# A change to a kernel

A Trainium2 kernel in Tile. Each change is traced through the code before it is run; then its result is given, and at the end why.

## The inputs

From the reference program:

~~~python
D_MODEL = 1024
BATCH = 1
SEQ = 512
DEPTH = 2
DEC_BATCH = 8
DEC_SEQ = 8
PAST_LEN = 4096
PAGE_SIZE = 128
MIX_W = D_MODEL
ATTN_W = MIX_W // 2
HEAD_DIM = 64
N_HEADS = ATTN_W // HEAD_DIM
N_KV_HEADS = 2
GROUP = N_HEADS // N_KV_HEADS
KV_W = N_KV_HEADS * HEAD_DIM
LRU_W = MIX_W - ATTN_W
N_LRU_BLOCKS = 8
LRU_BLOCK = LRU_W // N_LRU_BLOCKS
CONV_WIDTH = 4
RG_C = 8.0
WINDOW = 128
Q_BLOCK = 128
D_FF = ((8 * D_MODEL // 3 + 127) // 128) * 128
N_MOD = 9
FFN_RES = 0.5
IN_COLS = ATTN_W + 2 * KV_W + 2 * LRU_W
SPLITS = (ATTN_W, ATTN_W + KV_W, ATTN_W + 2 * KV_W, ATTN_W + 2 * KV_W + LRU_W)
RMS_EPS = 1e-6
NEG_INF = -1e30
kernel_name = 'hymba_rglru_swa_sink_alibi_macaron_adaln_step'
_drawn_inputs = setup_inputs
def setup_inputs(seed: int = 0) -> dict:
    key = jax.random.key(seed)
    ks = list(jax.random.split(key, 40))
    def nrm(shape, scale):
        return jax.random.normal(ks.pop(), shape, jnp.float32) * scale
    u = jax.random.uniform(ks.pop(), (DEPTH, LRU_W), jnp.float32, minval=0.9, maxval=0.999)
    a_base = u ** (1.0 / RG_C)
    lru_lambda = jnp.log(a_base) - jnp.log1p(-a_base)
    return {
        'x_prompt': nrm((BATCH, SEQ, D_MODEL), 1.0),
        'x_sample': nrm((DEC_BATCH, DEC_SEQ, D_MODEL), 1.0),
        'cache_k': nrm((DEPTH, DEC_BATCH, WINDOW, N_KV_HEADS, HEAD_DIM), 1.0),
        'cache_v': nrm((DEPTH, DEC_BATCH, WINDOW, N_KV_HEADS, HEAD_DIM), 1.0),
        'state_conv': nrm((DEPTH, DEC_BATCH, CONV_WIDTH - 1, LRU_W), 1.0),
        'state_lru': nrm((DEPTH, DEC_BATCH, LRU_W), 0.5),
        'c_prompt': nrm((BATCH, D_MODEL), 1.0),
        'c_sample': nrm((DEC_BATCH, D_MODEL), 1.0),
        'w_ada': nrm((DEPTH, D_MODEL, N_MOD * D_MODEL), 0.02),
        'b_ada': nrm((DEPTH, N_MOD * D_MODEL), 0.02),
        'w1_gate': nrm((DEPTH, D_MODEL, D_FF), D_MODEL ** -0.5),
        'w1_up': nrm((DEPTH, D_MODEL, D_FF), D_MODEL ** -0.5),
        'w1_down': nrm((DEPTH, D_FF, D_MODEL), D_FF ** -0.5),
        'w_in': nrm((DEPTH, D_MODEL, IN_COLS), D_MODEL ** -0.5),
        'q_gain': 1.0 + nrm((DEPTH, HEAD_DIM), 0.05),
        'k_gain': 1.0 + nrm((DEPTH, HEAD_DIM), 0.05),
        'sinks': nrm((DEPTH, N_HEADS), 0.5),
        'conv_w': nrm((DEPTH, CONV_WIDTH, LRU_W), CONV_WIDTH ** -0.5),
        'conv_b': nrm((DEPTH, LRU_W), 0.02),
        'w_rg': nrm((DEPTH, N_LRU_BLOCKS, LRU_BLOCK, LRU_BLOCK), LRU_BLOCK ** -0.5),
        'b_rg': nrm((DEPTH, LRU_W), 0.02),
        'w_ig': nrm((DEPTH, N_LRU_BLOCKS, LRU_BLOCK, LRU_BLOCK), LRU_BLOCK ** -0.5),
        'b_ig': nrm((DEPTH, LRU_W), 0.02),
        'lru_lambda': lru_lambda,
        'beta_attn': 1.0 + nrm((DEPTH, ATTN_W), 0.05),
        'beta_lru': 1.0 + nrm((DEPTH, LRU_W), 0.05),
        'w_out': nrm((DEPTH, MIX_W, D_MODEL), MIX_W ** -0.5),
        'w2_gate': nrm((DEPTH, D_MODEL, D_FF), D_MODEL ** -0.5),
        'w2_up': nrm((DEPTH, D_MODEL, D_FF), D_MODEL ** -0.5),
        'w2_down': nrm((DEPTH, D_FF, D_MODEL), D_FF ** -0.5),
    }
def setup_inputs(seed=0):
    import zlib
    import numpy as np
    out = dict(_drawn_inputs(seed))
    spreads = {}
    factors = {'q_gain': 4.65,
     'b_rg': 8.0,
     'b_ig': 7.903,
     'beta_attn': 2.945,
     'beta_lru': 3.219,
     'sinks': 3.888}
    for name, (base, spread) in spreads.items():
        noise = np.random.default_rng([zlib.crc32(name.encode()), seed]).standard_normal(out[name].shape)
        drawn = base * np.exp(spread * noise) if base else spread * noise
        out[name] = __import__('jax').numpy.asarray(drawn.astype(out[name].dtype))
    for name, factor in factors.items():
        out[name] = (out[name] * factor).astype(out[name].dtype)
    return out
~~~

## The kernel

This version passes the check below. Parts that the changes do not touch are left out, as marked.

~~~python
from contextlib import ExitStack
import numpy as np
import concourse.bass as bass
import concourse.bacc as bacc
import concourse.tile as tile
from concourse import mybir
from concourse.bass_utils import run_bass_kernel_spmd
from concourse.masks import make_identity
F32 = mybir.dt.float32
F32R = mybir.dt.float32r
I32 = mybir.dt.int32
AF = mybir.ActivationFunctionType
ALU = mybir.AluOpType
AX = mybir.AxisListType
PSUM = bass.MemoryType.PSUM
P = 128
D = 1024
KT = D // P
SEQ = 512
DEPTH = 2
NB = 8
TS = 8
NS = NB * TS
NT = NS + SEQ
HALF = NT // 2
DFF = 2816
FT = DFF // P
GROUPS = ((4, 4, 4, 2, 4, 4), (2, 4, 4, 4, 4, 4))
NA = (1, 4)
START = 8
ADA0 = 3
PLAIN = ((2, 1), (1, 1))
LATE = (0, 0)
T3POOL = True
ADA_AT = (0, 3, 6, 9)
HD = 64
NH = 8
NKV = 2
G = 4
W = 128
LW = 512
LC = LW // P
QB = SEQ // W
CW = 4
EPS = 1e-6
NSEQ = 1 + NB
NEG = -1e33
MAGIC = 0x5F3759DF
SLOT = 608
STEPS = (1, 4)
PEND = ((1, 3), 0)
MA1 = (0, 2)
CF = (19, 2, 2, 1, 1, 2, 1, 1, 0, 3, 2, 0, 1, 1, 0, 0, 1, 0, 2, 1, 0, 0, 1, 1, 1, 1, 1, 0, 0, 1, 1, 0, 1, 1, 1, 0, 1, 0, 2, 0, 0, 3, 1, 0, 0, 1, 2, 0)
WCUT = (2, 2)
HEAD = 2
HOLDW = True
E1, E2, E3 = True, ((2, 4), (0, 2), (0, 1), ()), 6
GATE0 = 0
SCAN = 22
LAG = 2
ROWS = [NS] + [P] * QB
COLS = [0] + [NS + n * W for n in range(QB)]
POOLK = ((2, 5, 7), (6, 7), (1, 6))
ACCP = ((), (), ())
MERGEP = (0, 1, 2)
SMUL = (0, 1)
TURN = (0, 1)
ATC = (0, 0)
QMUL = (0, 1, 0, 1)
KVC = (0, 1)
GELU_C = 0.7978845608028654
GELU_A = (0.044715 * GELU_C) ** 0.5
R_CW, R_CB, R_BR, R_BI, R_LAM, R_BL, R_SL, R_SC, R_BA, R_QG = 0, 8, 10, 12, 14, 16, 18, 34, 82, 84
NR = 86
def slope(h):
    return 2.0 ** (-8.0 * (h + 1) / NH)
def dist_tables():
    i = np.arange(W)[:, None]
    j = np.arange(2 * W)[None, :]
    d = W + i - j
    prompt = np.where((d >= 0) & (d <= W), -d, NEG).astype(np.float32)
    rows = np.arange(P)
    b4, g, t = rows // 32, rows // 8 % 4, rows % 8
    sample = np.full((2, P, W + NS), NEG, np.float32)
    j = np.arange(W)[None, :]
    d = W + t[:, None] - j
    near = np.where(d <= W, -d, NEG)
    cb, cj = np.arange(NS) // TS, np.arange(NS) % TS
    slopes = np.zeros((P, NKV + G), np.float32)
    slopes[:, NKV:] = np.where(g[:, None] == np.arange(G), 0.0, NEG)
    for bq in range(2):
        sample[bq, :, :W] = near
        own = (cb[None, :] == (4 * bq + b4)[:, None]) & (cj[None, :] <= t[:, None])
        sample[bq, :, W:] = np.where(own, -(t[:, None] - cj[None, :]), NEG)
    for kv in range(NKV):
        slopes[:, kv] = [-slope(kv * G + x) for x in g]
    qscale = np.zeros((P, G), np.float32)
    for kv in range(NKV):
        for x in range(G):
            qscale[kv * HD:(kv + 1) * HD, x] = HD ** -0.5 / slope(kv * G + x)
    return prompt, sample, slopes, qscale
class Norm:
    def __init__(self, net, srcs, width, out, pooled=()):
        self.net, self.srcs, self.width, self.out, self.mm, self.pooled = net, srcs, width, out, net.mm, pooled
    def add(self, i, bank=None):
        net, nc = self.net, self.net.nc
        if i == 0:
            self.acc = net.t("acc", [P, HALF])
            nc.scalar.activation(self.acc, self.srcs[0], AF.Square)
            return
        sq = net.t("sq", [P, HALF]) if bank is None else bank[:, :HALF]
        nc.scalar.activation(sq, self.srcs[i], AF.Square)
        r = (nc.gpsimd if i in self.pooled else nc.vector).tensor_tensor(self.acc, self.acc, sq, ALU.add)
        return None if i in self.pooled else r
    def reduce(self):
        net, nc, q = self.net, self.net.nc, 96
        self.rep = net.ps("nrm")
        for c in range(3):
            self.mm(self.rep[:q, HALF + c:HALF + c + 1], self.acc[:, c * q:(c + 1) * q], net.ones[:, 0:1], start=True, stop=True)
        var = net.t("tiny", [P, 16])
        nc.vector.tensor_scalar(var[:q, :3], self.rep[:q, HALF:HALF + 3], 1.0 / self.width, EPS, ALU.mult, ALU.add)
        y = net.newton(var[:q, :3], (q, 3))
        self.dgs = []
        for c in range(3):
            dg = net.t("diag", [P, P])[:, :q]
            nc.scalar.mul(dg[:q, :], net.ident[:q, :q], y[:, c:c + 1])
            self.dgs.append(dg)
    def finish(self):
        net, q = self.net, 96
        for c, dg in enumerate(self.dgs):
            self.mm(self.rep[:, c * q:(c + 1) * q], net.ones[:q, :], dg[:q, :], start=True, stop=True)
        self.out(self.rep)
class Net:
    def __init__(self, tc, ctx, I, O):
        self.tc, self.nc, self.I, self.O = tc, tc.nc, I, O
        self.cp = ctx.enter_context(tc.tile_pool(name="cp", bufs=1))
        self.sp = ctx.enter_context(tc.tile_pool(name="sp", bufs=1))
        self.pp = ctx.enter_context(tc.tile_pool(name="pp", bufs=1, space=PSUM))
        self.n = self.adan = 0
        self.flip = 0
        self.last = self.room = self.tail = self.hold = self.parts = None
        self.done = {}
        self.now, self.cur, self.queue, self.ended = 0, None, [], []
    BUFS = {"t": 14, "u": 12, "P": 4, "pT": 3, "raw": 4, "wh": 4, "wl": 4, "hn": 4, "sq": 2, "acc": 2, "nt": 3, "mod": 2,
            "tiny": 8, "blk": 1, "diag": 3, "kv0": 1, "pack": 1, "sm": 16, "qs": 1}
    BANKS = {"mm": 3, "sc": 2, "tp": 1, "pv": 1, "nrm": 1}
    def t(self, tag, shape, dt=F32):
        self.n += 1
        return self.sp.tile(shape, dt, tag=tag, name=f"{tag}_{self.n}", bufs=self.BUFS[tag])
    def slot(self, shape, dt=F32, tag="t"):
        n = 1
        for s in shape[1:]:
            n *= s
        tl = self.t(tag, [P, {"t": SLOT, "u": NT}.get(tag, 512)], dt)
        v = tl[:shape[0], :n]
        if len(shape) == 3:
            v = v.rearrange("p (a b) -> p a b", b=shape[2])
        return v
    def ps(self, tag="mm"):
        self.n += 1
        return self.pp.tile([P, 512], F32, tag=tag, name=f"ps_{tag}_{self.n}", bufs=self.BANKS[tag])
    def const(self, name, shape, dt=F32):
        return self.cp.tile(shape, dt, name=name, tag=name)
    def order(self, first, second):
        self.tc.add_manual_dep(second.ins, first.ins.name, mybir.DependencyInfo(
            mybir.DependencyClass.NoSync, mybir.DependencyReason.DATA), reason="order")
    def pin(self, r):
        if self.last is not None:
            self.tc.add_manual_dep(r.ins, self.last, mybir.DependencyInfo(
                mybir.DependencyClass.NoSync, mybir.DependencyReason.DATA), reason="order")
        self.last = r.ins.name
        return r
    def mm(self, *a, **k):
        return self.pin(self.nc.tensor.matmul(*a, **k))
    def tr(self, *a, **k):
        return self.pin(self.nc.tensor.transpose(*a, **k))
    def copy(self, out, in_):
        self.flip ^= 1
        if self.flip:
            self.nc.vector.tensor_copy(out, in_)
        else:
            self.nc.scalar.copy(out, in_)
    def split(self, hi, lo, src, pool=False):
        a = self.nc.scalar.copy(hi, src)
        b = (self.nc.gpsimd if pool else self.nc.vector).tensor_tensor(lo, src, hi.bitcast(F32), ALU.subtract)
        if self.hold:
            self.order(self.hold[0], a)
            if not pool:
                self.order(self.hold[1], b)
        return a, b
    def mm3(self, out, ws, xs, pin=False, mid=None):
        n = len(ws)
        mm = self.mm if pin else self.nc.tensor.matmul
        for k, ((wh, wl), (xh, xl)) in enumerate(zip(ws, xs)):
            if mid and k == n // 2:
                mid()
            mm(out, wh, xh, start=(k == 0), stop=False)
            mm(out, wh, xl, start=False, stop=False)
            mm(out, wl, xh, start=False, stop=(k == n - 1))
    def prod(self, out, w, x, start, stop):
        self.mm(out, w[0], x[0], start=start, stop=False)
        self.mm(out, w[0], x[1], start=False, stop=False)
        self.mm(out, w[1], x[0], start=False, stop=stop)
    def open_w(self, srcs):
        ws = []
        for tag, src in zip("ttur", srcs):
            w = []
            if tag == "r":
                raw = self.t("raw", [P, 2, 2, 4, P], F32R)
            for kh in range(2):
                hi, lo = [raw[:, kh, i] if tag == "r" else self.slot([P, 4, P], F32R, tag) for i in range(2)]
                self.split(hi, lo, src[:, 4 * kh:4 * kh + 4, :], True)
                w += [(hi[:, k, :], lo[:, k, :]) for k in range(4)]
            ws.append(w)
        return ws
    def open_ffn(self, l, ws):
        raws = self.load_pair(l, ws, 0)
        return self.open_w([r[:, :, j * P:(j + 1) * P] for j in range(2) for r in raws])
    def open_mixer(self, l):
        raws = [self.win(l, 768 + ch * 256) for ch in range(2)]
        return self.open_w([r[:, :, j * P:(j + 1) * P] for r in raws for j in range(2)])
# ... lines 222 to 237 left out
        nc, I = self.nc, self.I
# ... lines 239 to 251 left out
        pst = self.ps("tp")
# ... lines 253 to 260 left out
        pb = self.ps("tp")
# ... lines 262 to 264 left out
    def first_load(self, l, q):
        out = []
        for s in range(2):
            c0 = s * D + q * 256
            pieces = []
            for k, n in [(0, KT)] if q in (0, 3) else [(k, 2) for k in range(0, KT, 2)]:
                raw = self.t("raw", [P, 2048]).rearrange("p (k c) -> p k c", c=256) if n == KT else \
                    self.slot([P, 2, 256], tag="tu"[s])
                self.nc.sync.dma_start(raw, self.I["w_ada"][l].rearrange("(k p) f -> p k f", p=P)[:, k:k + n, c0:c0 + 256])
                pieces += [raw[:, i, :] for i in range(n)]
            out.append(pieces)
        return out
    def ada_first(self, l, loads):
        nc = self.nc
        mod = self.mods[l]
        for q, raws in enumerate(loads):
# ... lines 281 to 289 left out
            tp = self.ps("tp")
            self.tr(tp[:, :P], ev[:, :P], self.ident)
            out = mod[:, :16, :].rearrange("p (a r) s -> p a r s", a=2)[:, :, 2 * q:2 * q + 2, :]
            nc.vector.tensor_tensor(
                out, tp[:, :P].rearrange("p (a r s) -> p a r s", a=2, s=32)[:, :, :, :NSEQ],
                self.badaT[:, l, :16].rearrange("p (a r) -> p a r", a=2)[:, :, 2 * q:2 * q + 2].unsqueeze(3)
                .to_broadcast([P, 2, 2, NSEQ]), ALU.add)
            sc = mod[:, 8 + 2 * q:10 + 2 * q, :]
            nc.vector.tensor_scalar(sc, sc, 1.0, None, ALU.add)
            yield
    def load_x(self):
        nc, I = self.nc, self.I
        self.xT = self.const("xT", [P, KT, NT])
        self.ss = self.t("tiny", [P, 16])[:, :5]
        nc.gpsimd.memset(self.ss, 1.0)
        for t in range(5):
            rows, col = (NS, 0) if t == 0 else (P, NS + (t - 1) * P)
            xr = self.t("wl", [P, D]) if t == 0 else self.t("hn", [P, 4, NT]).rearrange("p a b -> p (a b)")[:, :D]
            src = I["x_sample"].rearrange("b t d -> (b t) d") if t == 0 else I["x_prompt"][0, (t - 1) * P:t * P, :]
            nc.sync.dma_start(xr[:rows, :], src)
            sq = self.t("wh", [P, D])
            nc.scalar.activation(sq[:rows, :], xr[:rows, :], AF.Square, accum_out=self.ss[:rows, t:t + 1])
            for kh in range(2):
                pt = self.ps(("mm", "sc")[kh])
                for k in range(4):
                    self.tr(pt[:, k * P:k * P + rows], xr[:rows, (kh * 4 + k) * P:(kh * 4 + k + 1) * P],
                                        self.ident[:rows, :rows])
                self.copy(self.xT[:, kh * 4:kh * 4 + 4, col:col + rows],
                          pt.rearrange("p (k c) -> p k c", c=P)[:, :, :rows])
    def first_norm(self):
        nc = self.nc
        nc.vector.tensor_scalar(self.ss, self.ss, 1.0 / D, EPS, ALU.mult, ALU.add)
        y = self.newton(self.ss, (P, 5))
        reps = [self.ps(tag) for tag in ("tp", "nrm")]
        for t in range(5):
            r = ROWS[t]
            dg = self.t("diag", [P, P])
            if t % 2:
                nc.scalar.mul(dg[:r, :r], self.ident[:r, :r], y[:r, t:t + 1])
            else:
                nc.vector.tensor_scalar(dg[:r, :r], self.ident[:r, :r], y[:r, t:t + 1], None, ALU.mult)
            for h in range(2):
                c0, c1 = max(COLS[t], h * HALF), min(COLS[t] + r, (h + 1) * HALF)
                if c0 < c1:
                    self.mm(reps[h][:, c0 - h * HALF:c1 - h * HALF], self.ones[:r, :], dg[:r, c0 - COLS[t]:c1 - COLS[t]],
                            start=True, stop=True)
        self.reps = []
        for ps in reps:
            self.reps.append(self.t("sq", [P, HALF]))
            nc.scalar.copy(self.reps[-1], ps[:, :HALF])
    def params(self):
        nc, I = self.nc, self.I
        R = self.slot([P, SLOT])[:NR, :LW]
        nc.gpsimd.memset(R, 0.0)
        q = nc.sync
        for r, nm in ((R_CB, "conv_b"), (R_BR, "b_rg"), (R_BI, "b_ig"), (R_LAM, "lru_lambda"), (R_BL, "beta_lru")):
            q.dma_start(R[r:r + DEPTH, :], I[nm])
        q.dma_start(R[R_CW:R_CW + 8, :], I["conv_w"].rearrange("l t w -> (l t) w"))
        q.dma_start(R[R_SL:R_SL + 2 * NB, :], I["state_lru"].rearrange("l b w -> (l b) w"))
        q.dma_start(R[R_SC:R_SC + 6 * NB, :], I["state_conv"].rearrange("l b t w -> (l b t) w"))
        for kv in range(NKV):
            q.dma_start(R[R_BA:R_BA + DEPTH, :].rearrange("p (g k d) -> p g k d", k=NKV, d=HD)[:, :, kv, :],
                        I["beta_attn"].rearrange("p (k g d) -> p k g d", g=G, d=HD)[:, kv])
            q.dma_start(R[R_QG:R_QG + DEPTH, kv * HD:(kv + 1) * HD], I["q_gain"])
        self.PT = self.const("PT", [P, LC, NR])
        ptp = self.ps("tp")
        for c in range(LC):
            nc.tensor.transpose(ptp[:, c * NR:(c + 1) * NR], R[:, c * P:(c + 1) * P], self.ident[:NR, :NR])
        nc.vector.tensor_copy(self.PT, ptp[:, :LC * NR].rearrange("p (c r) -> p c r", r=NR))
        lam = self.PT[:, :, R_LAM:R_LAM + DEPTH]
        def c8(name):
            return self.const(name, [P, LC, DEPTH])
        y, s, s2, acc, mx = c8("sy"), c8("ss"), c8("ss2"), c8("sacc"), c8("smx")
        nc.vector.scalar_tensor_tensor(y, lam, -1.0, lam, ALU.mult, ALU.min)
        nc.scalar.activation(y, y, AF.Exp)
# ... lines 365 to 384 left out
        self.kg = self.const("kg", [P, DEPTH, HD])
# ... lines 386 to 408 left out
    def ada_steps(self, l, first=0):
# ... lines 410 to 413 left out
        for cg in range(first, 5):
# ... lines 415 to 428 left out
            tp = self.ps("tp")
# ... lines 430 to 432 left out
            nc.vector.tensor_tensor(
                mod[:, k0:k0 + kn, :].rearrange("p (j i) s -> p i j s", i=nt),
                tp[:, :nt * P].rearrange("p (i j s) -> p i j s", j=4, s=32)[:, :, :, :NSEQ],
                self.badaT[:, l, k0:k0 + kn].rearrange("p (j i) -> p i j", i=nt).unsqueeze(3).to_broadcast([P, nt, 4, NSEQ]),
                ALU.add)
            if cg in (0, 2, 3):
                a = mod[:, k0 + (0 if cg == 2 else 8):k0 + (8 if cg == 2 else 16), :]
                nc.vector.tensor_scalar(a, a, 1.0, None, ALU.add)
            else:
                a = mod[:, k0:k0 + 8, :]
                nc.vector.tensor_scalar(a, a, 0.5, None, ALU.mult)
            yield
    def ada(self, n):
        for _ in range(n):
            if next(self.adaq, "end") == "end":
                return
            self.adan += 1
    def newton(self, var, shape):
        nc = self.nc
        y = self.t("tiny", [P, 16])
        t = self.t("tiny", [P, 16])
        r, c = shape
        y, t = y[:r, :c], t[:r, :c]
        nc.vector.tensor_scalar(t.bitcast(I32), var.bitcast(I32), 1, None, ALU.logical_shift_right)
        nc.vector.tensor_scalar(y.bitcast(I32), t.bitcast(I32), -1, MAGIC, ALU.mult, ALU.add)
        for _ in range(3):
            nc.vector.tensor_tensor(t, y, y, ALU.mult)
            nc.vector.scalar_tensor_tensor(t, t, -0.5, var, ALU.mult, ALU.mult)
            nc.vector.scalar_tensor_tensor(y, t, 1.5, y, ALU.add, ALU.mult)
        return y
    def new_hn(self):
        hi = [self.t("hn", [P, 4, NT], F32R) for _ in range(2)]
        lo = [self.t("hn", [P, 4, NT], F32R) for _ in range(2)]
        return hi, lo
    def modulate(self, hn, h, mod, s0, rep, kb=4, ks=range(KT), pooled=(), banks=None):
        nc = self.nc
        hi, lo = hn
        c0 = h * HALF
        p0 = NS if h == 0 else 0
        turn = [0]
        def mid(k=None):
            if banks is None or k in pooled:
                return self.t("nt", [P, HALF])
            turn[0] += 1
            return self.ps(banks[turn[0] % len(banks)])[:, :HALF]
        for k in ks:
            if h == 0 and k % kb == 0:
                t = mid()[:, :kb * NS].rearrange("p (k c) -> p k c", c=NS)
                nc.vector.tensor_tensor(t, self.xT[:, k:k + kb, :NS], rep[:, :NS].unsqueeze(1).to_broadcast([P, kb, NS]), ALU.mult)
                t4 = t.rearrange("p k (b i) -> p k b i", i=TS)
                for base, op in ((s0 + 8, ALU.mult), (s0, ALU.add)):
                    nc.vector.tensor_tensor(t4, t4, mod[:, base + k:base + k + kb, 1:].unsqueeze(3).to_broadcast([P, kb, NB, TS]), op)
                kk = k % 4
                self.split(hi[k // 4][:, kk:kk + kb, :NS], lo[k // 4][:, kk:kk + kb, :NS], t)
# ... lines 487 to 498 left out
    def xparts(self, hn, c0, n):
        return [(hn[0][k // 4][:, k % 4, c0:c0 + n], hn[1][k // 4][:, k % 4, c0:c0 + n]) for k in range(KT)]
    def update(self, m, h, ps, mod, g0):
        nc = self.nc
        c0 = h * HALF
        p0 = NS if h == 0 else 0
        if h == 0:
            tmp = ps[:, :NS].rearrange("p (b i) -> p b i", i=TS)
            nc.vector.tensor_tensor(tmp, tmp, mod[:, g0 + m, 1:].unsqueeze(2).to_broadcast([P, NB, TS]), ALU.mult)
            xs = self.xT[:, m, :NS].rearrange("p (b i) -> p b i", i=TS)
            nc.vector.tensor_tensor(xs, xs, tmp, ALU.add)
        xp = self.xT[:, m, c0 + p0:c0 + HALF]
        self.done[m, h] = ps
        self.upd = nc.vector.scalar_tensor_tensor(xp, ps[:, p0:HALF], mod[:, g0 + m, 0:1], xp, ALU.mult, ALU.add)
    def wsplit(self, src, shape, pool=False):
        hi = self.t("wh", [P, 1024], F32R)
        lo = self.t("wl", [P, 1024], F32R)
        a, b = shape
        hi = hi[:, :a * b].rearrange("p (a b) -> p a b", b=b)
        lo = lo[:, :a * b].rearrange("p (a b) -> p a b", b=b)
        n = WCUT[bool(pool)]
        for i in range(n):
            p = slice(i * a // n, (i + 1) * a // n)
            self.split(hi[:, p], lo[:, p], src[:, p], pool)
        return hi, lo
    def load_pair(self, l, ws, f0):
        raws = []
        for w in ws:
            raw = self.t("raw", [P, 2048]).rearrange("p (k c) -> p k c", c=256)
            self.nc.sync.dma_start(raw, self.I[w][l].rearrange("(k p) f -> p k f", p=P)[:, :, f0 * P:(f0 + 2) * P])
            raws.append(raw)
        return raws
    def ffn(self, l, ws, wd, s0, hn, pend, nxt, groups, ada_n, wo=None, open_next=None, start=None, raws=None, after=None):
        nc, I = self.nc, self.I
# ... lines 533 to 549 left out
                def act(j, h, pg, pu):
                    st = self.slot([P, HALF], tag="pT")
                    nc.scalar.activation(st, pg[:, :HALF], AF.Silu)
                    nc.vector.tensor_tensor(st, st, pu[:, :HALF], ALU.mult)
                    hh, hl = hts[j]
                    self.split(hh[:, h * HALF:(h + 1) * HALF], hl[:, h * HALF:(h + 1) * HALF], st)
# ... lines 556 to 569 left out
                    def done(b, h, ps):
                        if b % 2:
                            act(b // 2, h, pg[0], ps)
                        else:
                            pg[0] = ps
# ... lines 575 to 577 left out
                    def products(ps, j, wi, h, ks):
                        whi, wlo = wt[wi][j]
                        for k in ks:
                            for n, (w, x) in enumerate(((whi, 0), (whi, 1), (wlo, 0))):
                                self.mm(ps[:, :HALF], w[:, k, :], xs[h][k][x], start=k + n == 0, stop=k == KT - 1 and n == 2)
# ... lines 583 to 605 left out
            def head():
                for m, h in ((0, 0), (1, 0), (2, 0), (3, 0)) if halves else ((0, 0), (0, 1), (1, 0), (1, 1)):
                    heads.append(self.ps(("mm", "sc")[len(heads) % 2]))
                    self.down_part(heads[-1], h, units[m], hid, nf, slice(0, nf - 2), pin)
                self.end_pair()
            def down(m, h, tag):
                ps = heads.pop(0) if heads else None
                self.down_part(ps or self.ps(tag), h, units[m], hid, nf, slice(nf - 2 if ps else 0, nf), pin, (m, mod, g0))
# ... lines 614 to 642 left out
    def sums(self, hn):
        nc = self.nc
        def blk(kh, h):
            return [(hn[0][kh][:, k, h * HALF:(h + 1) * HALF], hn[1][kh][:, k, h * HALF:(h + 1) * HALF]) for k in range(4)]
        def new(hi, lo):
            hs, ls = [[self.slot([P, 2, HALF], F32R, tag) for _ in range(2)] for tag in (hi, lo)]
            return [(hs[k // 2][:, k % 2, :], ls[k // 2][:, k % 2, :]) for k in range(4)]
        b11, b12, b21, b22 = blk(0, 0), blk(0, 1), blk(1, 0), blk(1, 1)
        t1, t2, t4 = new("u", "u"), new("u", "t"), new("t", "t")
        def tt(eng, o, a, b, op):
            eng.tensor_tensor(o, *[x.bitcast(F32) if x.dtype == F32R else x for x in (a, b)], op)
# ... lines 654 to 669 left out
        for k in range(4):
# ... lines 671 to 674 left out
            self.split(*b12[k], a, T3POOL)
    def part(self, src):
        if self.room is None:
            self.room = self.t("wh", [P, 1024], F32R), self.t("wl", [P, 1024], F32R)
            w = [x[:, :512] for x in self.room]
        else:
            w = [x[:, 512:] for x in self.room]
            self.room = None
        hi, lo = [x.rearrange("p (k c) -> p k c", c=P) for x in w]
        self.split(hi, lo, src)
        return hi, lo
    def pair(self, raws, bs, hts, ada_n, late):
        gate = [self.slot([P, NT]) for _ in range(2)]
        up = [self.slot([P, NT], tag="u") for _ in range(2)]
        orders = ((1, 2, 3, 7, 6, 5, 4), (1, 2, 7, 6, 5, 3, 4)) if late else ((1, 7, 6, 2, 5, 3, 4),) * 2
        quads = [self.quad(orders[0], raws[0], bs, gate), self.quad(orders[1], raws[1], bs, up, gate, hts)]
        for n, q in enumerate((0, 0, 0, 1, 1, 0, 0, 0, 0, 1, 1, 1, 1) if late else (0, 0, 0, 0, 0, 0, 1, 0, 1, 1, 1, 1, 1)):
            next(quads[q])
            if n == 0:
                self.end_pair()
            if n in ADA_AT:
                self.ada(ada_n // len(ADA_AT) + (ADA_AT.index(n) < ada_n % len(ADA_AT)))
        self.tail = quads[1]
    def end_pair(self):
        if self.tail:
            next(self.tail)
            self.tail = None
# ... lines 702 to 704 left out
        def prod(ps, a, b, start):
            for k in range(4):
                for n, (x, y) in enumerate(((0, 0), (0, 1), (1, 0))):
                    nc.tensor.matmul(ps[:, :HALF], a[x][:, k, :], b[k][y], start=start and k + n == 0, stop=k == 3 and n == 2,
                                     skip_group_check=True)
# ... lines 710 to 717 left out
        def add(c, a, b):
            nc.vector.tensor_tensor(c, a, b, ALU.add)
# ... lines 720 to 762 left out
    def steps(self, nxt, m, h):
        last = (m - 1, h) if m else (KT - 1, 0)
        r = nxt[last[1]].add(last[0], self.done.pop(last)) if m or h else None
        if r:
            self.order(self.upd, r)
        if h and m == STEPS[0]:
            nxt[0].reduce()
        if h and m == STEPS[1]:
            nxt[0].finish()
    def down_part(self, ps, h, u, hid, nf, fs, pin=False, up=None):
        hs = slice(h * HALF, (h + 1) * HALF)
        mm = self.mm if pin else self.nc.tensor.matmul
        for f in range(nf)[fs]:
            for n, (x, y) in enumerate(((0, 0), (0, 1), (1, 0))):
                mm(ps[:, :HALF], u[x][:, f, :], hid[f][y][:, hs], start=f + n == 0, stop=f == nf - 1 and n == 2)
        if up:
            self.update(up[0], h, ps, *up[1:])
    def down(self, m, h, u, hid, nf, mod, g0, tag="mm", pin=False):
        self.down_part(self.ps(tag), h, u, hid, nf, slice(0, nf), pin, (m, mod, g0))
    def win(self, l, c0):
        raw = self.t("raw", [P, 2048]).rearrange("p (k c) -> p k c", c=256)
        self.nc.sync.dma_start(raw, self.I["w_in"][l].rearrange("(k p) f -> p k f", p=P)[:, :, c0:c0 + 256])
        return raw
    def layer_loads(self, l):
        nc, I, O = self.nc, self.I, self.O
        self.blk = blk = self.t("blk", [P, LC, 2, P])
        nc.gpsimd.memset(blk, 0.0)
        for gi, nm in enumerate(("w_rg", "w_ig")):
            for par in range(2):
                nc.sync.dma_start(blk[par * 64:par * 64 + 64, :, gi, par * 64:par * 64 + 64],
                                  I[nm][l].rearrange("(c two) i o -> two i c o", two=2)[par])
        for nm, o in (("cache_k", O[6]), ("cache_v", O[7])):
            nc.sync.dma_start(o[l, :, :W - TS], I[nm][l, :, TS:])
    def mixer(self, l, mod, hn, pend, nxt, wo, open_next):
        nc, I, O = self.nc, self.I, self.O
        PT = self.PT
# ... lines 799 to 807 left out
        def done(c, h, ps):
            xp = xps[c]
            if h == 0:
                nc.scalar.copy(xp[:, :88].rearrange("p (b t) -> p b t", t=11)[:, :, 3:],
                               ps[:, :NS].rearrange("p (b t) -> p b t", t=TS))
                nc.scalar.copy(xp[:, 91:91 + HALF - NS], ps[:, NS:HALF])
                return
            nc.scalar.copy(xp[:, 91 + HALF - NS:603], ps[:, :HALF])
            nc.gpsimd.tensor_copy(pack[:, c, :24].rearrange("p (b t) -> p b t", t=3),
                                  xp[:, :88].rearrange("p (b t) -> p b t", t=11)[:, :, 8:])
            nc.gpsimd.tensor_copy(pack[:, c, 24:27], xp[:, 600:603])
            xcs.append(self.lru_conv(l, c, xp))
        self.opening(wo, xs, ("mm", "sc") * 2, pend, done)
        st = {"l": l, "mod": mod, "hn": hn, "xs": xs, "pack": pack, "xcs": xcs, "nxt": nxt, "open_next": open_next}
        fill = self.stream(st)
        def f(n=1):
            for _ in range(n):
                self.tick()
                next(fill, None)
# ... lines 827 to 829 left out
        for n, nm in enumerate(("cache_k", "cache_v")):
            nc.sync.dma_start(caches[:, n], I[nm][l].rearrange("b w k d -> w b (k d)"))
        kT = st["kT"] = self.slot([P, NT], tag="u")
        qT = [self.slot([P, NT], tag="u") for _ in range(G)]
        qs = self.t("qs", [P, 256])
        def keys(t):
            r = ROWS[t]
            tp = self.ps("tp")
            self.tr(tp[:, :r], st["kt"][t][:r, :], self.ident[:r, :r])
            nc.scalar.copy(kT[:, COLS[t]:COLS[t] + r], tp[:, :r])
        def queries(t):
            r = ROWS[t]
            tp = self.ps("tp")
            for g in range(G):
                self.tr(tp[:, g * P:g * P + r], st["qtok"][t][:r, g * P:(g + 1) * P], self.ident[:r, :r])
            for g in range(G):
                if t == 0:
                    o = qs.rearrange("p (b g i) -> p g b i", g=G, i=TS)[:, g]
                    i = tp[:, g * P:g * P + r].rearrange("p (b i) -> p b i", i=TS)
                else:
                    o, i = qT[g][:, COLS[t]:COLS[t] + r], tp[:, g * P:g * P + r]
                if t and QMUL[g]:
                    nc.vector.tensor_scalar(o, i, self.qg[:, l, g:g + 1], None, ALU.mult)
                else:
                    nc.scalar.mul(o, i, self.qg[:, l, g:g + 1])
        def cache_keys(bq):
            tp = self.ps("tp")
            for b in range(4):
                self.tr(tp[:, b * P:(b + 1) * P], caches[:, 0, bq * 4 + b, :], self.ident)
            st["ckT"] = self.slot([P, 4, P], tag="pT")
            nc.scalar.copy(st["ckT"], tp.rearrange("p (b c) -> p b c", c=P))
        na = [self.merge(qT, h, [PT[:, g, R_BA + l:R_BA + l + 1] for g in range(G)], st.setdefault("al", [])) for h in range(2)]
        st["na"], st["at"] = na, qT
        def squares(h):
            if h == 0:
                st["al"] += [(self.slot([P, NT], F32R, "u"), self.slot([P, NT], F32R)) for _ in range(G)]
            for g in range(G):
                na[h].add(g)
            self.submit(na[h], NA[h])
# ... lines 869 to 891 left out
    def pack_out(self, l, pack):
        nc, O = self.nc, self.O
        tp = self.ps("tp")
        for c in range(LC):
            self.tr(tp[:36, c * P:(c + 1) * P], pack[:, c, :], self.ident)
        st = self.slot([36, 512], tag="pT")
        nc.vector.tensor_copy(st, tp[:36, :])
        nc.sync.dma_start(O[8][l].rearrange("b t w -> (b t) w"), st[:24, :])
        nc.sync.dma_start(O[4][l, 0], st[24:27, :])
        nc.sync.dma_start(O[9][l], st[27:35, :])
        nc.sync.dma_start(O[5][l], st[35:36, :])
    def stream(self, st):
        nc, I, O, PT = self.nc, self.I, self.O, self.PT
        l, mod, hn, xs = st["l"], st["mod"], st["hn"], st["xs"]
        def cols(ch):
            raw = self.win(l, ch * 256)
            return [self.wsplit(raw[:, 4 * kh:4 * kh + 4, :], (4, 256), True) for kh in range(2)]
        def tile(w, t, out):
            ps = self.ps()
            xt = self.xparts(hn, COLS[t], P)
            for k in range(KT):
                if k == 4:
                    yield
                wh, wl = w[k // 4]
                for n, (a, b) in enumerate(((xt[k][0], wh), (xt[k][1], wh), (xt[k][0], wl))):
                    self.mm(ps[:, :256], a, b[:, k % 4, :], start=(k + n == 0), stop=(k == KT - 1 and n == 2))
            out(ps, t, ROWS[t])
            yield
        st["kt"], st["vt"], st["qtok"] = [], [], {}
        ss = self.t("tiny", [P, 16])
        nc.gpsimd.memset(ss, 1.0)
        def kv(ps, t, r):
            if t == 0:
                c = self.t("kv0", [P, 2, P])
                kt, vt = c[:, 0, :], c[:, 1, :]
            else:
                if t == 1:
                    st["kv"] = [self.slot([P, 4, P], tag="u") for _ in range(2)]
                kt, vt = [x[:, t - 1, :] for x in st["kv"]]
            st["vt"].append(vt)
            st["kt"].append(kt)
            (nc.vector.tensor_copy if KVC[0] else nc.scalar.copy)(kt[:r, :], ps[:r, :P])
            (nc.vector.tensor_copy if KVC[1] else nc.scalar.copy)(vt[:r, :], ps[:r, P:256])
            self.row_sums(kt[:r, :], r, NKV, ss[:r, 2 * t:2 * t + 2])
            if t < 4:
                return
            nc.vector.tensor_scalar(ss[:, :10], ss[:, :10], 1.0 / HD, EPS, ALU.mult, ALU.add)
            y = self.newton(ss[:, :10], (P, 10))
            for t in range(5):
                r = ROWS[t]
                for h in range(NKV):
                    k = st["kt"][t][:r, h * HD:(h + 1) * HD]
                    nc.vector.scalar_tensor_tensor(k, k, y[:r, 2 * t + h:2 * t + h + 1], self.kg[:r, l, :], ALU.mult, ALU.mult)
            for t, o in ((0, O[6:8]), (4, O[2:4])):
                for dst, src in zip(o, (st["kt"][t], st["vt"][t])):
                    dst = dst[l, :, W - TS:].rearrange("b t k d -> b t (k d)") if t == 0 else dst[l, 0].rearrange("t k d -> t (k d)")
                    nc.sync.dma_start(dst, src[:ROWS[t], :])
        def q(ch):
            def out(ps, t, r):
                if ch == 0:
                    st["qtok"][t] = self.slot([P, 512], tag="u")
                qt = st["qtok"][t][:r, :]
                nc.scalar.copy(qt.rearrange("p (g k d) -> p g k d", k=NKV, d=HD)[:, :, ch, :],
                               ps[:r, :256].rearrange("p (g d) -> p g d", d=HD))
                if ch:
                    sm = self.t("tiny", [P, 16])[:r, :NH]
                    self.row_sums(qt, r, NH, sm)
                    nc.vector.tensor_scalar(sm, sm, 1.0 / HD, EPS, ALU.mult, ALU.add)
                    y = self.newton(sm, (r, NH))
                    q3 = qt.rearrange("p (h d) -> p h d", d=HD)
                    nc.vector.tensor_tensor(q3, q3, y.unsqueeze(2).to_broadcast([r, NH, HD]), ALU.mult)
            return out
        self.avs = []
        gates = iter([g for c in range(LC) for g in (self.lru_gates(l, c, st["xcs"][c]),) * 2])
        wkv, wq0 = cols(2), cols(0)
        wq1 = cols(1)
        order = [(wkv, t, kv) for t in range(5)]
        order += [(w, t, q(c)) for c, w, t in ((0, wq0, 0), (0, wq0, 1), (1, wq1, 0), (1, wq1, 1), (0, wq0, 2), (0, wq0, 3),
                                               (0, wq0, 4), (1, wq1, 2), (1, wq1, 3), (1, wq1, 4))]
        n = 0
        for w, t, out in order:
# ... lines 973 to 979 left out
            if n == SCAN:
                hss = self.lru_scan(l, self.avs)
                for c in range(LC):
                    nc.gpsimd.tensor_copy(st["pack"][:, c, 27:35], hss[c][:, 7:NS:TS])
                    nc.gpsimd.tensor_copy(st["pack"][:, c, 35:36], hss[c][:, NT - 1:NT])
        wts = []
        for ch in range(2):
# ... lines 987 to 993 left out
        def units(raw, mp):
            w = self.wsplit(raw[:, :, mp * 256:(mp + 1) * 256], (LC, 256), True)
            return [[x[:, :, j * P:(j + 1) * P] for x in w] for j in range(2)]
        ml = [(self.slot([P, NT], F32R), self.slot([P, NT], F32R)) for _ in range(LC)]
        nl = [self.merge(hss, h, [PT[:, c, R_BL + l:R_BL + l + 1] for c in range(LC)], ml) for h in range(2)]
        lru = []
        for h in range(2):
            hs = slice(h * HALF, (h + 1) * HALF)
            for c in range(LC):
                ps = self.ps()
                wt = wts[c]
                for k in range(KT):
                    if k == 4:
                        yield
                    self.prod(ps[:, :HALF], (wt[0][:, k, :], wt[1][:, k, :]), xs[h][k], k == 0, k == KT - 1)
                g = ps[:, :HALF]
                t = self.t("nt", [P, HALF])
                nc.scalar.activation(t, g, AF.Square, scale=GELU_A)
                nc.vector.scalar_tensor_tensor(t, t, GELU_C, g, ALU.add, ALU.mult)
                nc.scalar.activation(t, t, AF.Tanh)
                nc.vector.scalar_tensor_tensor(t, t, 1.0, g, ALU.add, ALU.mult)
                nc.vector.scalar_tensor_tensor(hss[c][:, hs], t, 0.5, hss[c][:, hs], ALU.mult, ALU.mult)
                nl[h].add(c)
                if h:
                    lru += units(raws[c // 2], c % 2)
                yield
            self.submit(nl[h])
        raws = []
        for u in range(2):
            raw = self.t("raw", [P, 2048]).rearrange("p (k c) -> p k c", c=512)
            for kv in range(NKV):
                nc.sync.dma_start(raw[kv * HD:(kv + 1) * HD],
                                  I["w_out"][l, kv * 256:(kv + 1) * 256, u * 512:(u + 1) * 512].rearrange("(g d) n -> d g n", d=HD))
            raws.append(raw)
        attn = []
        for h in range(2):
            self.flush(nl[h])
            for m in range(KT):
                self.down(m, h, lru[m], ml, LC, mod, 40, pin=True)
                if h and m % 2:
                    attn += units(raws[m // 4], m // 2 % 2)
# ... lines 1035 to 1043 left out
    def submit(self, norm, delay=2):
        self.queue.append((norm, self.now + delay))
    def tick(self):
        self.now += 1
        if self.cur:
            if self.now >= self.cur[1] + LAG:
                self.cur[0].finish()
                self.ended.append(self.cur[0])
                self.cur = None
        elif self.queue and self.queue[0][1] <= self.now:
            n = self.queue.pop(0)[0]
            n.reduce()
            self.cur = (n, self.now)
    def flush(self, norm):
        while norm not in self.ended:
            assert self.cur or self.queue
            self.tick()
    def row_sums(self, x, rows, nh, out):
        nc = self.nc
        sq = self.slot([P, 512], tag="P")[:rows, :nh * HD]
        nc.scalar.activation(sq, x, AF.Square)
        nc.vector.tensor_reduce(out, sq.rearrange("p (h d) -> p h d", d=HD), AX.X, ALU.add)
    def merge(self, srcs, h, betas, parts):
        nc = self.nc
        hs = slice(h * HALF, (h + 1) * HALF)
        def out(rep):
            for i, (s, b, (hi, lo)) in enumerate(zip(srcs, betas, parts)):
                t = self.t("nt", [P, HALF])
                nc.vector.scalar_tensor_tensor(t, s[:, hs], b, rep[:, :HALF], ALU.mult, ALU.mult)
                self.split(hi[:, hs], lo[:, hs], t, i in MERGEP)
        return Norm(self, [s[:, hs] for s in srcs], 512, out)
    def soft(self, l, rows_ps, pts, nd, scales, sinks, nh):
        nc = self.nc
        nm, es, dn = [self.t("sm", [P, 8])[:, :nh] for _ in range(3)]
        for i, (ps, p) in enumerate(zip(rows_ps, pts)):
# ... lines 1079 to 1086 left out
        for i, p in enumerate(pts):
            if SMUL[i]:
                nc.scalar.mul(p, p, dn[:, i:i + 1])
            else:
                nc.vector.tensor_scalar(p, p, dn[:, i:i + 1], None, ALU.mult)
    def prompt_chain(self, l, n, gp, qT, kT, vts, at):
        nc = self.nc
        nk = 1 if n == 0 else 2
# ... lines 1095 to 1103 left out
        for kv in range(NKV):
# ... lines 1105 to 1107 left out
        pTs = []
        def turn(kt):
            tp = self.ps("tp")
            for g in range(G):
                self.tr(tp[:, g * W:(g + 1) * W], pts[g][:, kt * W:(kt + 1) * W], self.ident)
            pTs.append(self.slot([P, 512], tag="pT"))
            if TURN[kt]:
                nc.vector.tensor_copy(pTs[-1], tp)
            else:
                nc.scalar.copy(pTs[-1], tp)
# ... lines 1118 to 1122 left out
        for kt in range(nk):
# ... lines 1124 to 1130 left out
    def sample_chain(self, l, bq, kv, qs, kT, st, caches, at):
        nc = self.nc
        NK = W + NS
        pr = slice(kv * HD, (kv + 1) * HD)
        ckT, vt = st["ckT"], st["vt"][0]
# ... lines 1136 to 1143 left out
        tp = self.ps("tp")
# ... lines 1145 to 1160 left out
        def col(r):
            return self.PT[:, c, r:r + 1]
# ... lines 1163 to 1167 left out
        def v3(a):
            return a.rearrange("p (b t) -> p b t", t=11)
# ... lines 1170 to 1173 left out
    def lru_gates(self, l, c, xc):
# ... lines 1175 to 1185 left out
        T = xc
# ... lines 1187 to 1195 left out
    def lru_scan(self, l, avs):
        nc = self.nc
        prev = self.lastexp
        for a, v, g in avs:
            r = nc.scalar.activation(v, v, AF.Sqrt, scale=0.25)
            self.tc.add_manual_dep(r.ins, prev, mybir.DependencyInfo(
                mybir.DependencyClass.NoSync, mybir.DependencyReason.DATA), reason="order")
            prev = r.ins.name
        hss = []
# ... lines 1205 to 1218 left out
        st = {}
        def one(m, h):
            if m % 4 == 0:
                st["ps"] = [self.ps(tag) for tag in ("tp", "pv", "nrm")]
                st["row"] = [self.slot([P, 512], tag="P") for _ in range(3)]
            for (c0, n, dst), ps, row in zip(pieces[h], st["ps"], st["row"]):
                nc.tensor.transpose(ps[:n, (m % 4) * P:(m % 4 + 1) * P], self.xT[:, m, c0:c0 + n], self.ident)
                if m % 4 == 3:
                    self.copy(row[:n, :], ps[:n, :])
                    nc.sync.dma_start(dst[:, (m - 3) * P:(m + 1) * P], row[:n, :])
        def after(m, h):
            if "last" in st:
                one(*st.pop("last"))
            st["last"] = (m, h)
            if h == 1 and m == KT - 1:
                one(m, h)
        return after
    def run(self):
# ... lines 1237 to 1253 left out
        def opened():
            for q in range(4):
                for h in range(2):
                    self.modulate(hn, h, self.mods[0], 0, self.reps[h], 2, range(2 * q, 2 * q + 2))
                yield q
        self.adaq = self.ada_steps(0, 1)
        box = {}
        def into(l, s0):
            def norm(h):
                def out(rep):
                    if h == 0:
                        box["hn"] = self.new_hn()
                    self.modulate(box["hn"], h, self.mods[l], s0, rep, pooled=POOLK[s0 // 24], banks=("tp", "pv"))
                return Norm(self, [self.xT[:, k, h * HALF:(h + 1) * HALF] for k in range(KT)], D, out, ACCP[s0 // 24])
            return [norm(h) for h in range(2)]
        def start(l):
            if l == 0:
                self.params()
            self.layer_loads(l)
# ... lines 1273 to 1288 left out
INS = ["x_prompt", "x_sample", "cache_k", "cache_v", "state_conv", "state_lru", "c_prompt", "c_sample",
# ... lines 1290 to 1292 left out
KV = (NKV, HD)
OUTS = [(1, SEQ, D), (NB, TS, D), (DEPTH, 1, W) + KV, (DEPTH, 1, W) + KV, (DEPTH, 1, CW - 1, LW), (DEPTH, 1, LW),
        (DEPTH, NB, W) + KV, (DEPTH, NB, W) + KV, (DEPTH, NB, CW - 1, LW), (DEPTH, NB, LW)]
def kernel(**inputs):
# ... lines 1297 to 1300 left out
    for name, a in items:
        arrays[f"in_{name}_dram"] = a
        aps[name] = nc.dram_tensor(f"in_{name}_dram", a.shape, mybir.dt.from_np(a.dtype), kind="ExternalInput").ap()
    outs = [nc.dram_tensor(f"out_{i}_dram", s, F32, kind="ExternalOutput").ap() for i, s in enumerate(OUTS)]
# ... lines 1305 to 1309 left out
~~~

## The check

Each version is built for the chip and then run in the instruction-level simulator with its race detector on. The run must end, and the outputs must be finite and agree with the reference within bounds. A version can fail by a data race, a semaphore race, a deadlock, NaN or inf, wrong values, a read of memory that it has not written, or a refusal by the build. The simulator fills memory that was never written with NaN and refuses most reads of bytes that still belong to an earlier tile. Tile gives a tile its slot at its first write; tiles of one tag take their slots in the order in which the code first writes them, while other ready work may be reordered; a deadlock over slots is found when the kernel is built.

## Change 1, to the kernel above

~~~diff
--- before.py
+++ after.py
@@ -60,7 +60,7 @@
 LAG = 2
 ROWS = [NS] + [P] * QB
 COLS = [0] + [NS + n * W for n in range(QB)]
-POOLK = ((2, 5, 7), (6, 7), (1, 6))
+POOLK = ((1, 3, 5, 7),) * 3
 ACCP = ((), (), ())
 MERGEP = (0, 1, 2)
 SMUL = (0, 1)
@@ -70,8 +70,8 @@
 KVC = (0, 1)
 GELU_C = 0.7978845608028654
 GELU_A = (0.044715 * GELU_C) ** 0.5
-R_CW, R_CB, R_BR, R_BI, R_LAM, R_BL, R_SL, R_SC, R_BA, R_QG = 0, 8, 10, 12, 14, 16, 18, 34, 82, 84
-NR = 86
+R_CW, R_CB, R_BR, R_BI, R_LAM, R_BL, R_SL, R_SC, R_BA, R_QG, R_KG = 0, 8, 10, 12, 14, 16, 18, 34, 82, 84, 86
+NR = 88
 def slope(h):
     return 2.0 ** (-8.0 * (h + 1) / NH)
 def dist_tables():
@@ -117,9 +117,7 @@
         self.rep = net.ps("nrm")
         for c in range(3):
             self.mm(self.rep[:q, HALF + c:HALF + c + 1], self.acc[:, c * q:(c + 1) * q], net.ones[:, 0:1], start=True, stop=True)
-        var = net.t("tiny", [P, 16])
-        nc.vector.tensor_scalar(var[:q, :3], self.rep[:q, HALF:HALF + 3], 1.0 / self.width, EPS, ALU.mult, ALU.add)
-        y = net.newton(var[:q, :3], (q, 3))
+        y = net.newton(self.rep[:q, HALF:HALF + 3], self.width, (q, 3), self.rep[:, HALF + 4:])
         self.dgs = []
         for c in range(3):
             dg = net.t("diag", [P, P])[:, :q]
@@ -318,9 +316,8 @@
                           pt.rearrange("p (k c) -> p k c", c=P)[:, :, :rows])
     def first_norm(self):
         nc = self.nc
-        nc.vector.tensor_scalar(self.ss, self.ss, 1.0 / D, EPS, ALU.mult, ALU.add)
-        y = self.newton(self.ss, (P, 5))
         reps = [self.ps(tag) for tag in ("tp", "nrm")]
+        y = self.newton(self.ss, D, (P, 5), reps[1][:, HALF:])
         for t in range(5):
             r = ROWS[t]
             dg = self.t("diag", [P, P])
@@ -351,6 +348,7 @@
             q.dma_start(R[R_BA:R_BA + DEPTH, :].rearrange("p (g k d) -> p g k d", k=NKV, d=HD)[:, :, kv, :],
                         I["beta_attn"].rearrange("p (k g d) -> p k g d", g=G, d=HD)[:, kv])
             q.dma_start(R[R_QG:R_QG + DEPTH, kv * HD:(kv + 1) * HD], I["q_gain"])
+            q.dma_start(R[R_KG:R_KG + DEPTH, kv * HD:(kv + 1) * HD], I["k_gain"])
         self.PT = self.const("PT", [P, LC, NR])
         ptp = self.ps("tp")
         for c in range(LC):
@@ -447,19 +445,20 @@
             if next(self.adaq, "end") == "end":
                 return
             self.adan += 1
-    def newton(self, var, shape):
-        nc = self.nc
-        y = self.t("tiny", [P, 16])
-        t = self.t("tiny", [P, 16])
+    def newton(self, src, width, shape, bank, keep=False):
+        nc = self.nc
         r, c = shape
-        y, t = y[:r, :c], t[:r, :c]
-        nc.vector.tensor_scalar(t.bitcast(I32), var.bitcast(I32), 1, None, ALU.logical_shift_right)
-        nc.vector.tensor_scalar(y.bitcast(I32), t.bitcast(I32), -1, MAGIC, ALU.mult, ALU.add)
-        for _ in range(3):
-            nc.vector.tensor_tensor(t, y, y, ALU.mult)
-            nc.vector.scalar_tensor_tensor(t, t, -0.5, var, ALU.mult, ALU.mult)
-            nc.vector.scalar_tensor_tensor(y, t, 1.5, y, ALU.add, ALU.mult)
-        return y
+        y = bank[:r, :c]
+        var, t = [self.t("tiny", [P, 16])[:r, :c] for _ in range(2)]
+        out = y if keep else self.t("tiny", [P, 16])[:r, :c]
+        nc.vector.tensor_scalar(var, src, 1.0 / width, EPS, ALU.mult, ALU.add)
+        nc.vector.tensor_scalar(y.bitcast(I32), var.bitcast(I32), 1, None, ALU.logical_shift_right)
+        nc.vector.tensor_scalar(y.bitcast(I32), y.bitcast(I32), -1, MAGIC, ALU.mult, ALU.add)
+        for i in range(3):
+            nc.vector.tensor_tensor(t, y, var, ALU.mult)
+            nc.vector.scalar_tensor_tensor(t, t, -0.5, y, ALU.mult, ALU.mult)
+            nc.vector.scalar_tensor_tensor(out if i == 2 else y, t, 1.5, y, ALU.add, ALU.mult)
+        return out
     def new_hn(self):
         hi = [self.t("hn", [P, 4, NT], F32R) for _ in range(2)]
         lo = [self.t("hn", [P, 4, NT], F32R) for _ in range(2)]
@@ -836,7 +835,7 @@
             r = ROWS[t]
             tp = self.ps("tp")
             self.tr(tp[:, :r], st["kt"][t][:r, :], self.ident[:r, :r])
-            nc.scalar.copy(kT[:, COLS[t]:COLS[t] + r], tp[:, :r])
+            nc.scalar.mul(kT[:, COLS[t]:COLS[t] + r], tp[:, :r], PT[:, 0, R_KG + l:R_KG + l + 1])
         def queries(t):
             r = ROWS[t]
             tp = self.ps("tp")
@@ -935,15 +934,15 @@
             self.row_sums(kt[:r, :], r, NKV, ss[:r, 2 * t:2 * t + 2])
             if t < 4:
                 return
-            nc.vector.tensor_scalar(ss[:, :10], ss[:, :10], 1.0 / HD, EPS, ALU.mult, ALU.add)
-            y = self.newton(ss[:, :10], (P, 10))
+            y = self.newton(ss[:, :10], HD, (P, 10), ps[:, 256:], True)
             for t in range(5):
-                r = ROWS[t]
-                for h in range(NKV):
-                    k = st["kt"][t][:r, h * HD:(h + 1) * HD]
-                    nc.vector.scalar_tensor_tensor(k, k, y[:r, 2 * t + h:2 * t + h + 1], self.kg[:r, l, :], ALU.mult, ALU.mult)
+                k = st["kt"][t][:ROWS[t], :].rearrange("p (k d) -> p k d", d=HD)
+                nc.vector.tensor_tensor(k, k, y[:ROWS[t], 2 * t:2 * t + 2].unsqueeze(2).to_broadcast([ROWS[t], NKV, HD]), ALU.mult)
             for t, o in ((0, O[6:8]), (4, O[2:4])):
-                for dst, src in zip(o, (st["kt"][t], st["vt"][t])):
+                ko = self.t("diag", [P, P])
+                kout, k = [x[:ROWS[t], :].rearrange("p (k d) -> p k d", d=HD) for x in (ko, st["kt"][t])]
+                nc.gpsimd.tensor_tensor(kout, k, self.kg[:ROWS[t], l:l + 1, :].to_broadcast([ROWS[t], NKV, HD]), ALU.mult)
+                for dst, src in zip(o, (ko, st["vt"][t])):
                     dst = dst[l, :, W - TS:].rearrange("b t k d -> b t (k d)") if t == 0 else dst[l, 0].rearrange("t k d -> t (k d)")
                     nc.sync.dma_start(dst, src[:ROWS[t], :])
         def q(ch):
@@ -956,8 +955,7 @@
                 if ch:
                     sm = self.t("tiny", [P, 16])[:r, :NH]
                     self.row_sums(qt, r, NH, sm)
-                    nc.vector.tensor_scalar(sm, sm, 1.0 / HD, EPS, ALU.mult, ALU.add)
-                    y = self.newton(sm, (r, NH))
+                    y = self.newton(sm, HD, (r, NH), ps[:, 256:], True)
                     q3 = qt.rearrange("p (h d) -> p h d", d=HD)
                     nc.vector.tensor_tensor(q3, q3, y.unsqueeze(2).to_broadcast([r, NH, HD]), ALU.mult)
             return out
@@ -1011,9 +1009,9 @@
                 nc.scalar.activation(t, g, AF.Square, scale=GELU_A)
                 nc.vector.scalar_tensor_tensor(t, t, GELU_C, g, ALU.add, ALU.mult)
                 nc.scalar.activation(t, t, AF.Tanh)
-                nc.vector.scalar_tensor_tensor(t, t, 1.0, g, ALU.add, ALU.mult)
-                nc.vector.scalar_tensor_tensor(hss[c][:, hs], t, 0.5, hss[c][:, hs], ALU.mult, ALU.mult)
-                nl[h].add(c)
+                nc.vector.scalar_tensor_tensor(g, t, 1.0, g, ALU.add, ALU.mult)
+                nc.vector.scalar_tensor_tensor(hss[c][:, hs], g, 0.5, hss[c][:, hs], ALU.mult, ALU.mult)
+                nl[h].add(c, ps)
                 if h:
                     lru += units(raws[c // 2], c % 2)
                 yield
~~~

### Trace

1. Hunks in order.
- `POOLK` becomes `((1, 3, 5, 7),) * 3`: pooled `k` in `modulate`, tag `nt`, banks `tp`/`pv`.
- `R_KG = 86`, `NR = 88`: rows of `R`, columns of `PT` and `ptp`.
- `Norm.reduce`: Newton's `y` moves into the `nrm` bank from column `HALF + 4`.
- `first_norm`: both `ps` calls move ahead of `newton`; `y` goes in `reps[1][:, HALF:]`.
- `params`: two more loads per layer stack, of `k_gain`.
- `newton`: new signature, PSUM iterate, up to three `tiny` tiles, regrouped products.
- `keys`: the copy becomes a multiply by `PT[:, 0, R_KG + l]`.
- `kv`: `y` in `ps[:, 256:]`, keys scaled without gain, gained copy `ko` in tag `diag` made by GpSimd.
- `q`: `y` in `ps[:, 256:]`.
- GELU: product written to `g` in PSUM, and `nl[h].add(c, ps)` squares into that bank.

2. `POOLK`. `into` reads `POOLK[s0 // 24]`; offsets 0, 24, 48 give indices 0, 1, 2, and the tuple has three entries. `mid(k)` returns SBUF `nt` for pooled `k`, so GpSimd gets no PSUM scratch; for k = 0, 2, 4, 6 it takes `self.ps(banks[...])`. The sample part calls `mid()` with `None`, and 4 * 64 = 256 columns fit in 288. Part of `modulate` is left out; its lines are not altered by this hunk. There is one more pooled `k` in the first norm and two more in the others, and each `nt` tile is consumed by its own `k`. No cycle appears in the printed lines.

3. `PT`. `R` is `slot([P, SLOT])[:NR, :LW]`, 88 rows. The memset covers all 88. The two new DMAs write rows 86 and 87, columns 0..63 and 64..127. `ptp[:, c * NR:(c + 1) * NR]` ends at 352 for c = 3, within 512. After the transpose, partition kv*64+d of `PT[:, 0, 86 + l]` holds `k_gain[l, d]`. Row 86 does not meet `R_QG` rows 84..85. Rows, columns and the writer before the first read all agree.

4. `newton` arithmetic. `t = y*var`, then `t = -0.5*t*y`, then `(t + 1.5)*y`: this is y(1.5 - 0.5 var y²), the same iteration. Seed: shift of `var`, then -1 times plus MAGIC, in place on int32. Trips i = 0, 1 write `y`; i = 2 writes `out`, which is `y` when `keep`.
Are the operands legal? Each instruction has at most one PSUM tensor input: `y` with `var`, `t` with `y`, `t` with `y`. The Trainium skill's PSUM page says a second PSUM input would be read as zeros, and that writes must be 4-byte; float32 and int32 are. Both conditions hold.

5. Tag `tiny`, 8 slots. `var` is first written, then `t` at i = 0, then `out` at i = 2, which is the order of the calls. `reduce` makes three tiles, as before (`var`, `y`, `t`). `first_norm` makes three beside `ss`. `q` with `keep` has `sm`, `var`, `t`: three, as before. `kv` has `ss`, `var`, `t`. The longest-held one is `ss` of the stream, leaving seven for groups of three, enough by count.

6. `reduce`: HALF = 288. Sums sit in columns 288..290, `y` in 292..294 on 96 partitions, and `finish` writes 0..287. Could the `start=True` in `finish` damage `y`? It clears written bits, not data, and the matmul reads `dg`, which depends on `out`, so `y` has had its last read. The Vector writes do not alter the bits. Different engines in this one bank are ordered by Tile's bank-level dependencies.

7. `first_norm`: `y` is `reps[1][:128, 288:293]`, and both banks are taken in the same tag order. The shift writes all 128 x 5 before any read; `self.ss` is preset to 1.0, so rows 64..127 of column 0 are finite. The matmuls on `reps[1]` reach column 287 at most and follow `dg`. For t = 0 `dg` uses rows :64; for t = 4 columns 448..575 fall in h = 1 at 160..287. Disjoint from `y`.

8. `kv` at t = 4. `ps[:, :256]` has its last product with `stop=True` before `out(ps, t, ROWS[t])`. `y = ps[:128, 256:266]`. The K copy is by ScalarE and the V copy by VectorE from this bank; the new Vector writes are ordered against the ScalarE read by the bank dependency. Then `k` [rows, 2, 64] is multiplied by `y[:, 2t:2t+2]` broadcast: t = 0 gives columns 0,1 on 64 rows, t = 2 gives 4,5, t = 4 gives 8,9. One input is PSUM.
The gain is removed from `kt`; who restores it? `keys` multiplies row kv*64+d by the gain for every t, including the sample block. Cached keys go through `cache_keys`, which never had it. The outputs get it from `self.kg[:ROWS[t], l:l + 1, :]`, [rows, 1, 64] broadcast to [rows, 2, 64]. The loading of `kg` is left out; the old code read these same elements as the gain for the outputs. All three uses balance.

9. `ko`: `diag`, 3 slots. GpSimd reads `kt` and `kg`, writes `ko`, all SBUF, legal for it. The DMA reads `ko[:ROWS[t], :]`: 64 rows for t = 0, 128 for t = 4, exactly the rows written. Could `ko` wait on diagonals kept from `reduce` to `finish`? At that point the mixer's norms cannot have been submitted: `na` needs attention, which needs these keys, and `nl[h].add` comes after the scan. `pend` is handled in `opening`, partly left out. Even if it were unfinished, its `finish` uses no `ko`, and the splits and matmuls ahead of it do not need `ko`. A later `dg` waits only for a DMA out.

10. `q`: for ch = 1, `ps[:r, 256:264]` takes `y`, and matmul output ends at 255. The broadcast multiply has `q3` in SBUF and `y` in PSUM. For ch = 0 nothing changes. Bank `mm` is held longer, but its release depends on `row_sums` and Vector work only, none of it a later matmul.

11. GELU. `g = (t + 1)*g` has inputs SBUF `t` and PSUM `g`; then `hss = (g*0.5)*hss`. Value unchanged. `add(0, ps)` returns after writing `acc` and ignores the bank. For c = 1..3 `sq = bank[:, :288]`, written by ScalarE after the last read of `g`, then Vector adds it to `acc`: one PSUM input. `merge` builds `Norm(..., 512, out)` with `pooled=()`, so GpSimd never reads the bank.

12. Can those banks deadlock? The bank for c >= 1 is now held until `acc` accepts the add. `acc` has 2 slots, released by `reduce`, whose matmuls stand in the pinned PE order. A block needs three `mm` banks held (c = 1, 2, 3) while both `acc` slots belong to norms reduced later on PE. `submit(nl[0])` has delay 2 and each c has two yields, so `nl[0].reduce` falls near `nl[1].add(0)`. A queued `na[h]` is served about three ticks apart, and `flush(nl[h])` forces the reduction before the `down` products of that half. The exact interleaving with `squares` is left out, so this closes on the tick distances, not on a full order.

13. Weighing. Values, shapes, operand memories and first writes all hold in the printed code. The riskiest new access is the square in `nl[h].add(c, ps)`, with its longer hold on an `mm` bank; `n.reduce()` in `tick`, a few yields after each `submit`, closes it. The remaining doubt is a slot deadlock in the unseen interleaving. The forecast is a pass.

Verdict before the run: it passes the check (chance of passing: 83 in 100).

### Result

The version passed the check.

## Why change 1 passed

A near version read memory that it had not written, or went out of bounds:

~~~text
RuntimeError: Attempt to read data for sbuf tensor kv0_838_5933 (id: 629) accessed memory that's partially uninitialized
~~~

From that version to this one:

~~~diff
--- before.py
+++ after.py
@@ -940,8 +940,8 @@
                 nc.vector.tensor_tensor(k, k, y[:ROWS[t], 2 * t:2 * t + 2].unsqueeze(2).to_broadcast([ROWS[t], NKV, HD]), ALU.mult)
             for t, o in ((0, O[6:8]), (4, O[2:4])):
-                kout = self.t("diag", [P, P])
-                nc.gpsimd.tensor_tensor(kout.rearrange("p (k d) -> p k d", d=HD), st["kt"][t].rearrange("p (k d) -> p k d", d=HD),
-                                        self.kg[:, l:l + 1, :].to_broadcast([P, NKV, HD]), ALU.mult)
-                for dst, src in zip(o, (kout, st["vt"][t])):
+                ko = self.t("diag", [P, P])
+                kout, k = [x[:ROWS[t], :].rearrange("p (k d) -> p k d", d=HD) for x in (ko, st["kt"][t])]
+                nc.gpsimd.tensor_tensor(kout, k, self.kg[:ROWS[t], l:l + 1, :].to_broadcast([ROWS[t], NKV, HD]), ALU.mult)
+                for dst, src in zip(o, (ko, st["vt"][t])):
                     dst = dst[l, :, W - TS:].rearrange("b t k d -> b t (k d)") if t == 0 else dst[l, 0].rearrange("t k d -> t (k d)")
                     nc.sync.dma_start(dst, src[:ROWS[t], :])
~~~

The easiest place to break is the gained key copy for `t == 0`. `kv0` has 128 partitions, but `kt[:r, :]` is written only for `ROWS[0]`, which is 64. The passing version cuts both tiles with `x[:ROWS[t], :]` and cuts `self.kg[:ROWS[t], l:l + 1, :]` to match. The GpSimd product therefore reads 64 written rows, and the DMA takes the same rows through `src[:ROWS[t], :]`.

The near version read all of `st["kt"][t]` with a `[P, NKV, HD]` broadcast, so partitions 64 to 127 of `kv0` were read unwritten. The message names `kv0_838_5933` as partially uninitialized. For `t == 4` all 128 rows are written, so only the first trip breaks. The deciding rule is the check's refusal of unwritten reads, seen in the message. The DMA kept only 64 rows, so the stale half would not have reached DRAM; that is not run on a chip.

The values also balance: `keys` puts the gain back through row `R_KG + l` of `PT`, and the output copy uses `kg`. In `newton` each instruction has at most one PSUM tensor input, as the Trainium skill's PSUM page requires of VectorE.

The trace in hindsight. The forecast was right. Step 9 came nearest: it counted "64 rows for t = 0, 128 for t = 4" for the output tile, but did not test the GpSimd read of `kt` against the rows `kv` writes, which is where the near version failed. Step 13 ranked the square into the `mm` bank as riskiest instead. Steps 2 and 12 rested partly on left-out lines of `modulate`, `mixer` and `stream`, and step 9 on those of `opening`. The pass settles their open doubts about a slot deadlock over `nt`, `diag`, `mm` and `acc` for this build, and the `kg` loading that step 8 could not see gives values good enough for the outputs.

To carry over. When a per-row-block operation is widened or moved to another engine, compare the partitions of every input with the rows its producer wrote in the short block, even where the later DMA drops the extra rows.
